# Modulated transformer block: attention, retention, gated merge and convolutional feed-forward

A Trainium2 kernel in Tile, and a series of changes to it. Each change is traced through the code, then its result is given.

The kernel keeps the 256 tokens transposed in `xT` and streams every weight matrix through `wpool` in chunks of up to 1024 columns, loaded by `load_split` on the sync queue or, for `w_ada`, by `ada` on the gpsimd queue. TensorE sums the products in eight one-bank PSUM tiles of tag `ps`. ScalarE and VectorE normalise, gate and evacuate them into 2 KiB tiles of tag `u`, of which `upool` holds 53. `ada` computes the modulation columns of `mod` with fused multiply-and-sum instructions on VectorE, interleaved with the matmul loops. The relative bias makes a round trip through the DRAM tile `bdram`, so that shifted rows can be read back and reversed into `bias`. All ordering follows from the tiles' accesses: a reader waits for its writer, and a new tile waits until every accessor of the slot's earlier tile is done.

## The inputs

The reference program's inputs, by name, type and shape:

~~~text
x: float32 [1, 256, 2048]
c: float32 [1, 2048]
w_ada: float32 [1, 2048, 12288]
b_ada: float32 [1, 12288]
norm1_g: float32 [1, 2048]
w_in: float32 [1, 2048, 13312]
q_norm_g: float32 [1, 128]
k_norm_g: float32 [1, 128]
rel_bias: float32 [32, 8]
ret_norm_g: float32 [1, 2048]
w_attn_br: float32 [1, 1024, 2048]
w_ret_br: float32 [1, 2048, 2048]
w_o: float32 [1, 2048, 2048]
norm2_g: float32 [1, 2048]
w_up: float32 [1, 2048, 11264]
conv_w: float32 [1, 3, 11264]
conv_b: float32 [1, 11264]
w_down: float32 [1, 5632, 2048]
~~~

## The kernel

This version passes the check below.

~~~python
import math
from contextlib import ExitStack
import numpy as np
import concourse.bass as bass
import concourse.tile as tile
from concourse import mybir
from concourse.masks import make_identity
from concourse._compat import with_exitstack
F32 = mybir.dt.float32
F32R = mybir.dt.float32
AF = mybir.ActivationFunctionType
ALU = mybir.AluOpType
AX = mybir.AxisListType
P = 128
D = 2048
S = 256
KC = D // P
HEADS = 8
FFN = 5632
FT = FFN // P
NADA = 6 * D // P
EPS = 1e-6
MASKED = -1e30
C_BADA = 0
C_G1 = C_BADA + NADA
C_G2 = C_G1 + KC
C_GR = C_G2 + KC
C_CW = C_GR + KC
C_CB = C_CW + 2 * FT * 3
C_GQ = C_CB + 2 * FT
C_GK = C_GQ + 1
N_SMALL = C_GK + 1
@with_exitstack
def block_kernel(ctx, tc, a, out):
    nc = tc.nc
    cpool = ctx.enter_context(tc.tile_pool(name="cpool", bufs=1))
    upool = ctx.enter_context(tc.tile_pool(name="upool", bufs=53))
    wpool = ctx.enter_context(tc.tile_pool(name="wpool", bufs=3))
    tpool = ctx.enter_context(tc.tile_pool(name="tpool", bufs=4))
    spool = ctx.enter_context(tc.tile_pool(name="spool", bufs=4))
    psum = ctx.enter_context(tc.tile_pool(name="psum", bufs=8, space=bass.MemoryType.PSUM))
    dpool = ctx.enter_context(tc.tile_pool(name="dpool", bufs=1, space=bass.MemoryType.DRAM))
    early = ExitStack()
    epool = early.enter_context(tc.tile_pool(name="epool", bufs=1))
    def unit(name, dt=F32, shape=(P, 2, S), pool=upool):
        return pool.tile(list(shape), dt, tag="u", name=name)
    def tmp(name, shape=(P, S)):
        return tpool.tile(list(shape), F32, tag="t", name=name)
    def small(name, w):
        return spool.tile([P, w], F32, tag="s", name=name)
    def bank(name):
        return psum.tile([P, 512], F32, tag="ps", name=name)
    crow = epool.tile([P, D], F32, name="crow")
    nc.sync.dma_start(crow, a["c"].to_broadcast([P, D]))
    xT = cpool.tile([P, KC, S], F32, name="xT")
    for q in range(4):
        nc.sync.dma_start(xT[:, 4 * q:4 * q + 4, :], a["xT"][:, 4 * q:4 * q + 4, :])
    sm = cpool.tile([P, N_SMALL], F32, name="sm")
    nc.sync.dma_start(sm, a["small"])
    ones = cpool.tile([P, P], F32, name="ones")
    nc.vector.memset(ones, 1.0)
    ident = cpool.tile([P, P], F32, name="ident")
    make_identity(nc, ident)
    eps = cpool.tile([P, 1], F32, name="eps")
    nc.vector.memset(eps, EPS)
    mod = cpool.tile([P, NADA], F32, name="mod")
    cosT = epool.tile([P, S], F32, name="cosT")
    sinT = epool.tile([P, S], F32, name="sinT")
    nc.scalar.activation(crow, crow, AF.Silu)
    def load_split(src, w, name):
        raw = wpool.tile([P, 1024], F32, tag="raw", name=f"raw_{name}", bufs=4)
        nc.sync.dma_start(raw[:, :w], src)
        return raw, raw
    def ada(jt):
        parts = small(f"adap_{jt}", 2)
        for h in range(2):
            t = wpool.tile([P, 1024], F32, tag="ada", name=f"ada_{jt}_{h}", bufs=3)
            nc.gpsimd.dma_start(t, a["w_ada"][jt, :, h * 1024:(h + 1) * 1024])
            nc.vector.scalar_tensor_tensor(t, t, 1.0, crow[:, h * 1024:(h + 1) * 1024],
                                           op0=ALU.mult, op1=ALU.mult, accum_out=parts[:, h:h + 1])
        nc.vector.scalar_tensor_tensor(mod[:, jt:jt + 1], parts[:, 0:1], parts[:, 1:2],
                                       sm[:, C_BADA + jt:C_BADA + jt + 1], op0=ALU.add, op1=ALU.add)
    def split_act(dst, src, shift=None):
        if shift is None:
            nc.scalar.copy(dst[:, 0], src)
            nc.vector.tensor_tensor(dst[:, 1], src, dst[:, 0].bitcast(F32), op=ALU.subtract)
        else:
            nc.scalar.activation(dst[:, 0], src, AF.Identity, bias=shift)
            nc.vector.scalar_tensor_tensor(dst[:, 1], src, shift, dst[:, 0].bitcast(F32),
                                           op0=ALU.add, op1=ALU.subtract)
    def mm3(ps, w_hi, w_lo, act, first, last, **kw):
        nc.tensor.matmul(ps, w_hi, act[:, 0], start=first, stop=last, **kw)
        pass
    def col_tile(ps, dram, acts, name):
        n = len(acts)
        for k0 in range(0, n, 8):
            m = min(8, n - k0)
            hi, lo = load_split(dram[:, k0 * P:(k0 + m) * P], m * P, f"{name}_{k0}")
            for k in range(m):
                s = slice(k * P, (k + 1) * P)
                mm3(ps, hi[:, s], lo[:, s], acts[k0 + k], k0 + k == 0, k0 + k == n - 1)
    def rstd_of(dst, src, n, scale):
        nc.scalar.activation(dst, src, AF.Sqrt, bias=eps, scale=scale)
        nc.vector.reciprocal(dst, dst)
    stat = bank("stat1")
    for q in range(8):
        sq = tmp(f"sq1_{q}", (P, 2, S))
        nc.scalar.activation(sq, xT[:, 2 * q:2 * q + 2, :], AF.Square)
        for k in range(2):
            nc.tensor.matmul(stat[:, :S], ones, sq[:, k, :], start=(q == 0 and k == 0),
                             stop=(q == 7 and k == 1))
    rstd = cpool.tile([P, S], F32, name="rstd")
    rstd_of(rstd, stat[:, :S], S, 1.0 / D)
    def norm_tile(k, g_col, shift0, scale0, name):
        am = small(f"am_{name}", 1)
        nc.vector.scalar_tensor_tensor(am, mod[:, scale0 + k:scale0 + k + 1], 1.0, sm[:, g_col + k:g_col + k + 1],
                                       op0=ALU.add, op1=ALU.mult)
        t = tmp(f"ht_{name}")
        nc.vector.scalar_tensor_tensor(t, xT[:, k, :], am, rstd, op0=ALU.mult, op1=ALU.mult)
        h = unit(f"h_{name}", F32R)
        split_act(h, t, mod[:, shift0 + k:shift0 + k + 1])
        return h
    rel = epool.tile([32, HEADS], F32, name="rel")
    nc.sync.dma_start(rel, a["rel_bias"])
    onehot = epool.tile([32, 383], F32, name="onehot")
    nc.sync.dma_start(onehot, a["onehot"])
    maskrow = epool.tile([HEADS, 383], F32, name="maskrow")
    nc.sync.dma_start(maskrow, a["maskrow"])
    psr = bank("psr")
    nc.tensor.matmul(psr[:HEADS, :383], rel, onehot, start=True, stop=True)
    brow = epool.tile([HEADS, 383], F32, name="brow")
    nc.vector.tensor_tensor(brow, psr[:HEADS, :383], maskrow, op=ALU.add)
    bdram = dpool.tile([HEADS, 383], F32, name="bdram")
    nc.sync.dma_start(bdram, brow)
    bias = []
    for h in range(HEADS):
        t = tmp(f"brev_{h}", (P, S))
        row = bdram[h:h + 1, :]
        nc.sync.dma_start(t, bass.AP(tensor=row.tensor, offset=row.offset, ap=[[1, P], [1, S]]))
        u = unit(f"bias_{h}", shape=(P, 384))
        nc.gpsimd.tensor_copy(u[:, P:], t[:, ::-1])
        nc.gpsimd.tensor_copy(u[:, :P], t[:, P - 1::-1])
        bias.append(u)
    g0 = [bank(f"g0_{b}") for b in range(8)]
    h1 = []
    for k in range(KC):
        ada(KC + k)
        ada(k)
        h = norm_tile(k, C_G1, 0, KC, f"1_{k}")
        h1.append(h)
        for half in range(2):
            hi, lo = load_split(a["w_qk"][k * P:(k + 1) * P, half * 1024:(half + 1) * 1024], 1024, f"qk_{k}_{half}")
            for j in range(8):
                n = half * 8 + j
                s = slice(j * P, (j + 1) * P)
                ps = g0[n // 2][:, (n % 2) * S:(n % 2 + 1) * S]
                nc.tensor.matmul(ps, hi[:, s], h[:, 0], start=(k == 0 and n % 2 == 0), stop=(k == KC - 1),
                                 skip_group_check=True)
                pass
    nc.sync.dma_start(cosT, a["cos"])
    nc.sync.dma_start(sinT, a["sin"])
    qk = []
    for b in range(8):
        raw = tmp(f"qkraw_{b}", (P, 512))
        nc.vector.tensor_copy(raw, g0[b])
        sq = tmp(f"qksq_{b}", (P, 512))
        nc.scalar.activation(sq, g0[b], AF.Square)
        st = bank(f"qkst_{b}")
        nc.tensor.matmul(st, ones, sq, start=True, stop=True)
        rs = tmp(f"qkrs_{b}", (P, 512))
        rstd_of(rs, st, 512, 1.0 / P)
        t = unit(f"qk_{b}", shape=(P, 512))
        g = C_GQ if b < 4 else C_GK
        nc.vector.scalar_tensor_tensor(t, raw, sm[:, g:g + 1], rs, op0=ALU.mult, op1=ALU.mult)
        qk.append(t)
    def qk_head(base, h):
        return qk[base + h // 2][:, (h % 2) * S:(h % 2 + 1) * S]
    def row_block(dram, name):
        ps = [bank(f"{name}_{t}") for t in range(2)]
        for c in range(8):
            hi, lo = load_split(dram[:, c * 1024:(c + 1) * 1024], 1024, f"{name}_{c}")
            for k in range(2):
                act = h1[2 * c + k]
                s = slice(k * 512, (k + 1) * 512)
                for t in range(2):
                    ts = slice(t * P, (t + 1) * P)
                    first, last = c == 0 and k == 0, c == 7 and k == 1
                    nc.tensor.matmul(ps[t], act[:, 0, ts], hi[:, s], start=first, stop=last)
                    pass
        us = [unit(f"{name}_u{i}") for i in range(2)]
        for t in range(2):
            for i in range(2):
                nc.scalar.copy(us[i][:, t, :], ps[t][:, i * S:(i + 1) * S])
        return us
    va = []
    for b in range(2):
        va += row_block(a["w_va"][b], f"va{b}")
    yaT = []
    def attention(h):
        ps = bank(f"sc_{h}")
        q, k = qk_head(0, h), qk_head(4, h)
        nc.tensor.matmul(ps[:, 0:P], q[:, 0:P], k[:, 0:P], start=True, stop=True)
        nc.tensor.matmul(ps[:, P:384], q[:, P:S], k, start=True, stop=True)
        lg = tmp(f"lg_{h}", (P, 384))
        nc.vector.scalar_tensor_tensor(lg, ps[:, :384], P ** -0.5, bias[h], op0=ALU.mult, op1=ALU.add)
        mx = small(f"mx_{h}", 2)
        nc.vector.tensor_reduce(mx[:, 0:1], lg[:, 0:P], axis=AX.X, op=ALU.max, negate=True)
        nc.vector.tensor_reduce(mx[:, 1:2], lg[:, P:384], axis=AX.X, op=ALU.max, negate=True)
        sums = small(f"sums_{h}", 2)
        nc.scalar.activation(lg[:, 0:P], lg[:, 0:P], AF.Exp, bias=mx[:, 0:1], accum_out=sums[:, 0:1])
        nc.scalar.activation(lg[:, P:384], lg[:, P:384], AF.Exp, bias=mx[:, 1:2], accum_out=sums[:, 1:2])
        rs = small(f"rsum_{h}", 2)
        nc.vector.reciprocal(rs, sums)
        nc.vector.tensor_scalar_mul(lg[:, 0:P], lg[:, 0:P], rs[:, 0:1])
        nc.vector.tensor_scalar_mul(lg[:, P:384], lg[:, P:384], rs[:, 1:2])
        pt = bank(f"pt_{h}")
        for i in range(3):
            nc.tensor.transpose(pt[:, i * P:(i + 1) * P], lg[:, i * P:(i + 1) * P], ident)
        pts = tmp(f"pts_{h}", (P, 384))
        nc.scalar.copy(pts, pt[:, :384])
        v = va[h // 2]
        hs = slice((h % 2) * P, (h % 2 + 1) * P)
        po = bank(f"po_{h}")
        nc.tensor.matmul(po[:, :S], v[:, 0, hs], pts[:, 0:S], start=True, stop=False)
        nc.tensor.matmul(po[:, P:S], v[:, 1, hs], pts[:, S:384], start=False, stop=True)
        y = unit(f"yaT_{h}", F32R)
        split_act(y, po[:, :S])
        yaT.append(y)
    qkr = []
    for b in range(8):
        ps = bank(f"qkr_{b}")
        for i in range(2):
            col_tile(ps[:, i * S:(i + 1) * S], a["w_col"][2 * b + i], h1, f"qkr{b}_{i}")
        sw = tmp(f"sw_{b}", (P, 2, S))
        psv = ps.rearrange("p (a t) -> p a t", a=2)
        nc.scalar.copy(sw[0:64], psv[64:128])
        nc.scalar.copy(sw[64:128], psv[0:64])
        t = unit(f"qkr_{b}")
        for i in range(2):
            nc.vector.tensor_tensor(t[:, i, :], psv[:, i, :], cosT, op=ALU.mult)
            nc.vector.tensor_tensor(sw[:, i, :], sw[:, i, :], sinT, op=ALU.mult)
        nc.vector.tensor_tensor(t, t, sw, op=ALU.add)
        qkr.append(t)
        attention(b)
        if b % 2 == 1:
            ada(2 * KC + b // 2)
    vr = []
    for b in range(4):
        vr += row_block(a["w_vr"][b], f"vr{b}")
    dec = []
    for h in range(HEADS):
        t = unit(f"dec_{h}", shape=(P, 384))
        nc.sync.dma_start(t, a["decay"][h])
        dec.append(t)
    yrT = []
    def retention(h, sg):
        q, k = qkr[h // 2][:, h % 2, :], qkr[4 + h // 2][:, h % 2, :]
        ps = bank(f"rs_{h}")
        nc.tensor.matmul(ps[:, 0:S], k[:, 0:P], q, start=True, stop=True)
        nc.tensor.matmul(ps[:, S:384], k[:, P:S], q[:, P:S], start=True, stop=True)
        st = tmp(f"st_{h}", (P, 384))
        nc.vector.tensor_tensor(st, ps[:, :384], dec[h], op=ALU.mult)
        py = bank(f"py_{h}")
        v = vr[h]
        nc.tensor.matmul(py[:, 0:S], st[:, 0:P], v[:, 0], start=True, stop=True)
        nc.tensor.matmul(py[:, S:512], st[:, P:S], v[:, 0], start=True, stop=False)
        nc.tensor.matmul(py[:, S:512], st[:, S:384], v[:, 1], start=False, stop=True)
        mv = small(f"mv_{h}", 4)
        for t in range(2):
            bs = small(f"bs_{h}_{t}", 6)
            nc.vector.bn_stats(bs, py[:, t * S:(t + 1) * S])
            nc.vector.bn_aggr(mv[:, 2 * t:2 * t + 2], bs)
        rs = small(f"rrs_{h}", 2)
        nc.scalar.activation(rs, mv.rearrange("p (t s) -> p t s", s=2)[:, :, 1], AF.Sqrt, bias=eps)
        nc.vector.reciprocal(rs, rs)
        yn = tmp(f"yn_{h}", (P, 2, S))
        for t in range(2):
            nc.vector.tensor_scalar(yn[:, t], py[:, t * S:(t + 1) * S], mv[:, 2 * t:2 * t + 1], rs[:, t:t + 1],
                                    op0=ALU.subtract, op1=ALU.mult)
        pt = bank(f"rpt_{h}")
        for e in range(2):
            for t in range(2):
                nc.tensor.transpose(pt[:, (2 * e + t) * P:(2 * e + t + 1) * P], yn[:, t, e * P:(e + 1) * P], ident)
        for e in range(2):
            t = tmp(f"yrt_{h}_{e}")
            nc.vector.scalar_tensor_tensor(t, pt[:, e * S:(e + 1) * S], sm[:, C_GR + 2 * h + e:C_GR + 2 * h + e + 1],
                                           sg[:, e], op0=ALU.mult, op1=ALU.mult)
            y = unit(f"yrT_{h}_{e}", F32R)
            split_act(y, t)
            yrT.append(y)
    for h in range(HEADS):
        ps = bank(f"gr_{h}")
        for i in range(2):
            col_tile(ps[:, i * S:(i + 1) * S], a["w_col"][16 + 2 * h + i], h1, f"gr{h}_{i}")
        sg = unit(f"sg_{h}")
        nc.scalar.activation(sg.rearrange("p a t -> p (a t)"), ps, AF.Silu)
        retention(h, sg)
        for i in range(4):
            ada(2 * KC + 4 + 4 * h + i)
    merged = []
    for n in range(KC):
        ps = bank(f"ya_{n}")
        col_tile(ps[:, 0:S], a["w_attn_br"][n], yaT, f"ya{n}")
        col_tile(ps[:, S:512], a["w_col"][32 + n], h1, f"ga{n}")
        sg = tmp(f"sga_{n}")
        nc.scalar.activation(sg, ps[:, S:512], AF.Sigmoid)
        if n % 2 == 0:
            mu = unit(f"m_{n}")
        m = mu[:, n % 2]
        nc.vector.tensor_tensor(m, ps[:, 0:S], sg, op=ALU.mult)
        merged.append(m)
        if n < 12:
            ada(2 * KC + 36 + n)
    mT = []
    for n in range(KC):
        ps = bank(f"yr_{n}")
        col_tile(ps[:, 0:S], a["w_ret_br"][n], yrT, f"yr{n}")
        col_tile(ps[:, S:512], a["w_col"][48 + n], h1, f"gb{n}")
        sg = tmp(f"sgb_{n}")
        nc.scalar.activation(sg, ps[:, S:512], AF.Sigmoid)
        t = tmp(f"myr_{n}")
        nc.vector.tensor_tensor(t, ps[:, 0:S], sg, op=ALU.mult)
        nc.vector.tensor_tensor(t, t, merged[n], op=ALU.add)
        u = unit(f"mT_{n}", F32R)
        split_act(u, t)
        mT.append(u)
        ada(5 * KC + n)
    ssq = cpool.tile([P, S], F32, name="ssq")
    for n in range(KC):
        ps = bank(f"o_{n}")
        col_tile(ps[:, 0:S], a["w_o"][n], mT, f"o{n}")
        nc.vector.scalar_tensor_tensor(xT[:, n, :], ps[:, 0:S], mod[:, 2 * KC + n:2 * KC + n + 1], xT[:, n, :],
                                       op0=ALU.mult, op1=ALU.add)
        if n == 0:
            nc.scalar.activation(ssq, xT[:, n, :], AF.Square)
        else:
            sq = tmp(f"sq2_{n}")
            nc.scalar.activation(sq, xT[:, n, :], AF.Square)
            nc.vector.tensor_tensor(ssq, ssq, sq, op=ALU.add)
    stat = bank("stat2")
    nc.tensor.matmul(stat[:, :S], ones, ssq, start=True, stop=True)
    rstd_of(rstd, stat[:, :S], S, 1.0 / D)
    h2 = [norm_tile(k, C_G2, 3 * KC, 4 * KC, f"2_{k}") for k in range(KC)]
    early.close()
    lpool = ctx.enter_context(tc.tile_pool(name="lpool", bufs=7))
    gT = []
    for f in range(FT):
        ps = bank(f"up_{f}")
        conv = []
        for i in range(2):
            col_tile(ps[:, i * S:(i + 1) * S], a["w_up"][2 * f + i], h2, f"up{f}_{i}")
            n = i * FT + f
            w = [sm[:, C_CW + 3 * n + j:C_CW + 3 * n + j + 1] for j in range(3)]
            u = tmp(f"cv_{f}_{i}")
            o = i * S
            nc.scalar.activation(u, ps[:, o:o + S], AF.Identity, bias=sm[:, C_CB + n:C_CB + n + 1], scale=w[2])
            nc.vector.scalar_tensor_tensor(u[:, 1:], ps[:, o:o + S - 1], w[1], u[:, 1:], op0=ALU.mult, op1=ALU.add)
            nc.vector.scalar_tensor_tensor(u[:, 2:], ps[:, o:o + S - 2], w[0], u[:, 2:], op0=ALU.mult, op1=ALU.add)
            conv.append(u)
        nc.scalar.activation(conv[1], conv[1], AF.Silu)
        nc.vector.tensor_tensor(conv[0], conv[0], conv[1], op=ALU.mult)
        u = unit(f"gT_{f}", F32R, pool=upool if f < FT - 7 else lpool)
        split_act(u, conv[0])
        gT.append(u)
    for n in range(KC):
        ps = bank(f"dn_{n}")
        col_tile(ps[:, 0:S], a["w_down"][n], gT, f"dn{n}")
        t = tmp(f"out_{n}")
        nc.vector.scalar_tensor_tensor(t, ps[:, 0:S], mod[:, 5 * KC + n:5 * KC + n + 1], xT[:, n, :],
                                       op0=ALU.mult, op1=ALU.add)
        nc.scalar.dma_start(out[n], t)
def _tables():
    f32 = np.float32
    half = P // 2
    freqs = np.power(f32(10000.0), -np.arange(half, dtype=f32) / f32(half)).astype(f32)
    ang = np.arange(S, dtype=f32)[None, :] * freqs[:, None]
    cos, sin = np.cos(ang).astype(f32), np.sin(ang).astype(f32)
    gamma = np.log1p(-np.power(2.0, -5.0 - np.arange(HEADS)))
    diff = np.arange(S)[None, :] - np.arange(P)[:, None]
    dec = np.where(diff >= 0, np.exp(gamma[:, None, None] * np.maximum(diff, 0)), 0.0) * P ** -0.5
    dec = np.concatenate([dec, dec[:, :, :P]], axis=2)
    dist = np.arange(383) - 127
    n = np.maximum(dist, 0)
    nf = np.maximum(n, 1).astype(f32)
    large = 16 + (np.log(nf / f32(16)) / f32(math.log(8.0)) * f32(16)).astype(np.int32)
    bucket = np.where(n < 16, n, np.minimum(large, 31))
    onehot = (np.arange(32)[:, None] == bucket[None, :]) & (dist >= 0)[None, :]
    mask = np.broadcast_to(np.where(dist >= 0, 0.0, MASKED), (HEADS, 383))
    return {
        "cos": np.concatenate([cos, cos]).astype(f32),
        "sin": np.concatenate([-sin, sin]).astype(f32),
        "decay": np.ascontiguousarray(dec.astype(f32)),
        "onehot": np.ascontiguousarray(onehot.astype(f32)),
        "maskrow": np.ascontiguousarray(mask.astype(f32)),
    }
def _col_tiles(w):
    k, n = w.shape
    return np.ascontiguousarray(
        w.reshape(k // P, P, n // P, P).transpose(2, 1, 0, 3)).reshape(n // P, P, k)
def _row_blocks(w):
    k, n = w.shape
    return np.ascontiguousarray(
        w.reshape(k // P, P, n // 512, 512).transpose(2, 1, 0, 3)).reshape(n // 512, P, k * 4)
def _cols(v):
    return np.asarray(v).reshape(-1, P).T
def kernel(x, c, w_ada, b_ada, norm1_g, w_in, q_norm_g, k_norm_g, rel_bias, ret_norm_g, w_attn_br, w_ret_br,
           w_o, norm2_g, w_up, conv_w, conv_b, w_down):
    import concourse.bacc as bacc
    from concourse.bass_utils import run_bass_kernel_spmd
    (x, c, w_ada, b_ada, norm1_g, w_in, q_norm_g, k_norm_g, rel_bias, ret_norm_g, w_attn_br, w_ret_br, w_o,
     norm2_g, w_up, conv_w, conv_b, w_down) = (np.asarray(v) for v in (
         x, c, w_ada, b_ada, norm1_g, w_in, q_norm_g, k_norm_g, rel_bias, ret_norm_g, w_attn_br, w_ret_br, w_o,
         norm2_g, w_up, conv_w, conv_b, w_down))
    wi = w_in[0]
    up = _col_tiles(w_up[0])
    arrays = {
        "xT": np.ascontiguousarray(x[0].T.reshape(KC, P, S).transpose(1, 0, 2)),
        "c": np.ascontiguousarray(c),
        "small": np.ascontiguousarray(np.concatenate([
            _cols(b_ada[0]), _cols(norm1_g[0]), _cols(norm2_g[0]), _cols(ret_norm_g[0]),
            conv_w[0].reshape(3, 2 * FT, P).transpose(2, 1, 0).reshape(P, -1), _cols(conv_b[0]),
            _cols(q_norm_g[0]), _cols(k_norm_g[0])], axis=1)),
        "w_ada": np.ascontiguousarray(w_ada[0].T).reshape(NADA, P, D),
        "w_qk": np.ascontiguousarray(wi[:, 0:2048]),
        "w_va": _row_blocks(wi[:, 2048:3072]),
        "w_vr": _row_blocks(wi[:, 5120:7168]),
        "w_col": _col_tiles(np.concatenate([wi[:, 3072:5120], wi[:, 7168:]], axis=1)),
        "rel_bias": np.ascontiguousarray(rel_bias),
        "w_attn_br": _col_tiles(w_attn_br[0]),
        "w_ret_br": _col_tiles(w_ret_br[0]),
        "w_o": _col_tiles(w_o[0]),
        "w_up": np.ascontiguousarray(np.stack([up[:FT], up[FT:]], axis=1)).reshape(2 * FT, P, D),
        "w_down": _col_tiles(w_down[0]),
        **_tables(),
    }
    nc = bacc.Bacc("TRN2", target_bir_lowering=False, num_devices=1)
    aps = {n: nc.dram_tensor(f"in_{n}", v.shape, mybir.dt.from_np(v.dtype), kind="ExternalInput").ap()
           for n, v in arrays.items()}
    out = nc.dram_tensor("out_T", (KC, P, S), F32, kind="ExternalOutput").ap()
    with tile.TileContext(nc) as tc:
        block_kernel(tc, aps, out)
    r = run_bass_kernel_spmd(nc, [{f"in_{n}": v for n, v in arrays.items()}], core_ids=[0])
    got = r.results[0]["out_T"]
    return np.ascontiguousarray(got.reshape(D, S).T)[None]
~~~

## The check

Each version is built for the chip and then run in the instruction-level simulator with its race detector on. The run must end, and the outputs must be finite and agree with the reference within bounds. A version can fail by a data race (a PSUM bank conflict among them), a semaphore race, a deadlock, NaN or inf, wrong values, a read of memory that it has not written, or a refusal by the build. The simulator fills memory that was never written with NaN and refuses most reads of bytes that still belong to an earlier tile. Tile gives a tile its slot at its first write; tiles of one tag take their slots in the order in which the code first writes them, while other ready work may be reordered; a deadlock over slots is found when the kernel is built.

## Change 1, to the kernel above

~~~diff
--- before.py
+++ after.py
@@ -7,7 +7,7 @@
 from concourse.masks import make_identity
 from concourse._compat import with_exitstack
 F32 = mybir.dt.float32
-F32R = mybir.dt.float32
+F32R = mybir.dt.float32r
 AF = mybir.ActivationFunctionType
 ALU = mybir.AluOpType
 AX = mybir.AxisListType
@@ -70,7 +70,11 @@
     def load_split(src, w, name):
         raw = wpool.tile([P, 1024], F32, tag="raw", name=f"raw_{name}", bufs=4)
         nc.sync.dma_start(raw[:, :w], src)
-        return raw, raw
+        hi = wpool.tile([P, 1024], F32R, tag="hi", name=f"hi_{name}")
+        nc.scalar.copy(hi[:, :w], raw[:, :w])
+        lo = wpool.tile([P, 1024], F32R, tag="lo", name=f"lo_{name}")
+        nc.vector.tensor_tensor(lo[:, :w], raw[:, :w], hi[:, :w].bitcast(F32), op=ALU.subtract)
+        return hi, lo
     def ada(jt):
         parts = small(f"adap_{jt}", 2)
         for h in range(2):
@@ -89,8 +93,9 @@
             nc.vector.scalar_tensor_tensor(dst[:, 1], src, shift, dst[:, 0].bitcast(F32),
                                            op0=ALU.add, op1=ALU.subtract)
     def mm3(ps, w_hi, w_lo, act, first, last, **kw):
-        nc.tensor.matmul(ps, w_hi, act[:, 0], start=first, stop=last, **kw)
-        pass
+        nc.tensor.matmul(ps, w_hi, act[:, 0], start=first, stop=False, **kw)
+        nc.tensor.matmul(ps, w_hi, act[:, 1], start=False, stop=False, **kw)
+        nc.tensor.matmul(ps, w_lo, act[:, 0], start=False, stop=last, **kw)
     def col_tile(ps, dram, acts, name):
         n = len(acts)
         for k0 in range(0, n, 8):
@@ -154,9 +159,10 @@
                 n = half * 8 + j
                 s = slice(j * P, (j + 1) * P)
                 ps = g0[n // 2][:, (n % 2) * S:(n % 2 + 1) * S]
-                nc.tensor.matmul(ps, hi[:, s], h[:, 0], start=(k == 0 and n % 2 == 0), stop=(k == KC - 1),
+                nc.tensor.matmul(ps, hi[:, s], h[:, 0], start=(k == 0 and n % 2 == 0), stop=False,
                                  skip_group_check=True)
-                pass
+                nc.tensor.matmul(ps, hi[:, s], h[:, 1], start=False, stop=False, skip_group_check=True)
+                nc.tensor.matmul(ps, lo[:, s], h[:, 0], start=False, stop=(k == KC - 1), skip_group_check=True)
     nc.sync.dma_start(cosT, a["cos"])
     nc.sync.dma_start(sinT, a["sin"])
     qk = []
@@ -185,8 +191,9 @@
                 for t in range(2):
                     ts = slice(t * P, (t + 1) * P)
                     first, last = c == 0 and k == 0, c == 7 and k == 1
-                    nc.tensor.matmul(ps[t], act[:, 0, ts], hi[:, s], start=first, stop=last)
-                    pass
+                    nc.tensor.matmul(ps[t], act[:, 0, ts], hi[:, s], start=first, stop=False)
+                    nc.tensor.matmul(ps[t], act[:, 1, ts], hi[:, s], start=False, stop=False)
+                    nc.tensor.matmul(ps[t], act[:, 0, ts], lo[:, s], start=False, stop=last)
         us = [unit(f"{name}_u{i}") for i in range(2)]
         for t in range(2):
             for i in range(2):
~~~

The change makes `F32R` `float32r`, has `load_split` produce separate `hi` and `lo` weight tiles, and replaces each single matmul in `mm3`, the `w_qk` loop and `row_block` by three products. Two things are to be checked: whether the pools, with the new `hi` and `lo` slots, still fit in SBUF, and whether the three products accumulate into one group under their `start` flags.

`wpool` defaults to 3 buffers, so `hi` and `lo`, at 1024 four-byte elements a tile, take 12,288 bytes per partition each. With `raw` (16,384) and `ada` (12,288) the pool needs 53,248. `upool` is 53 × 2,048 = 108,544, `cpool` 21,836, `tpool` 8,192, `spool` 96 and `epool` 14,868. The sum is 206,784. The Trainium skill's page "SBUF — State Buffer" leaves about 208 KiB, 212,992 bytes, so the pools fit. `lpool`, 14,336 bytes, opens after `early.close()` returns `epool`.

In `mm3` only the first product carries `start=first`; the other two add. In the `w_qk` loop `start` falls on even `n` at `k == 0`. By the Trainium skill's page "PSUM — Partial Sum Buffer" it clears the written bits of the whole 2 KiB bank, so the odd `n` overwrites clean columns and then adds. A second `col_tile` in a bank clears bits only, and the finished sums stay. In `row_block` each `ps[t]` is its own bank. Each of the three products pairs two `F32R` tiles, and each sum is one group.

Verdict: it passes the check.

Result: the version passed the check.

## Change 2, to the kernel above

~~~diff
--- before.py
+++ after.py
@@ -120,6 +120,25 @@
         h = unit(f"h_{name}", F32R)
         split_act(h, t, mod[:, shift0 + k:shift0 + k + 1])
         return h
+    g0 = [bank(f"g0_{b}") for b in range(8)]
+    h1 = []
+    for k in range(KC):
+        ada(KC + k)
+        ada(k)
+        h = norm_tile(k, C_G1, 0, KC, f"1_{k}")
+        h1.append(h)
+        for half in range(2):
+            hi, lo = load_split(a["w_qk"][k * P:(k + 1) * P, half * 1024:(half + 1) * 1024], 1024, f"qk_{k}_{half}")
+            for j in range(8):
+                n = half * 8 + j
+                s = slice(j * P, (j + 1) * P)
+                ps = g0[n // 2][:, (n % 2) * S:(n % 2 + 1) * S]
+                nc.tensor.matmul(ps, hi[:, s], h[:, 0], start=(k == 0 and n % 2 == 0), stop=False,
+                                 skip_group_check=True)
+                nc.tensor.matmul(ps, hi[:, s], h[:, 1], start=False, stop=False, skip_group_check=True)
+                nc.tensor.matmul(ps, lo[:, s], h[:, 0], start=False, stop=(k == KC - 1), skip_group_check=True)
+    nc.sync.dma_start(cosT, a["cos"])
+    nc.sync.dma_start(sinT, a["sin"])
     rel = epool.tile([32, HEADS], F32, name="rel")
     nc.sync.dma_start(rel, a["rel_bias"])
     onehot = epool.tile([32, 383], F32, name="onehot")
~~~

The change inserts, before `rel` is loaded, a second copy of the `g0` loop with three products per weight tile; the original loop stays after the bias code. Two things are to be checked: whether the `g0` that `qk` reads holds only the original loop's sums, and whether the inserted loop's `ps` and `u` slots are released in time for `psr` and the later tiles.

The original loop runs `g0 = [bank(f"g0_{b}") for b in range(8)]` and `h1 = []` again, so `qk` and all later code see eight new banks and sixteen new `h` tiles. In each new bank the first product, even `n` at `k == 0`, has `start` set. The Trainium skill's page "PSUM — Partial Sum Buffer" has this clear the written bits of the whole 2 KiB bank, so both column halves are overwritten before anything adds. The inserted sums, which count `raw` twice since `hi` and `lo` are one tile, never enter. `ada` and the `cosT` and `sinT` loads only rewrite equal values.

No line reads the inserted `g0`, so each bank is free after its 16 × 2 × 3 = 96 matmuls. Those read only `h` and `raw` tiles, which wait for neither `psr` nor `brev`. `psr` then takes a freed bank, and the second `g0` follows. In tag `u`, 16 inserted `h`, 8 `bias` and 16 new `h` make 40 of 53 slots, and each inserted `h` is freed by its own pass's matmuls.

Verdict: it passes the check.

Result: the version passed the check.

## Change 3, to the kernel above

~~~diff
--- before.py
+++ after.py
@@ -185,8 +185,9 @@
                 for t in range(2):
                     ts = slice(t * P, (t + 1) * P)
                     first, last = c == 0 and k == 0, c == 7 and k == 1
-                    nc.tensor.matmul(ps[t], act[:, 0, ts], hi[:, s], start=first, stop=last)
-                    pass
+                    nc.tensor.matmul(ps[t], act[:, 0, ts], hi[:, s], start=first, stop=False)
+                    nc.tensor.matmul(ps[t], act[:, 1, ts], hi[:, s], start=False, stop=False)
+                    nc.tensor.matmul(ps[t], act[:, 0, ts], lo[:, s], start=False, stop=last)
         us = [unit(f"{name}_u{i}") for i in range(2)]
         for t in range(2):
             for i in range(2):
~~~

The change replaces the single matmul in `row_block` by three, which add `act[:, 1]` with `hi` and `act[:, 0]` with `lo` to the same `ps[t]`. Two things are to be checked: whether `start=first` and `stop=last` still bracket one accumulation per `ps[t]`, and whether `lo` as `load_split` returns it holds only what `hi` leaves out.

For each `ps[t]` the loops now issue 8 × 2 × 3 = 48 matmuls. Only the first product at `c == 0 and k == 0` has `start` set, and only the third at `c == 7 and k == 1` has `stop`. `ps[0]` and `ps[1]` are separate banks, so neither start clears the other's bits. All 48 products add into one group.

`load_split` ends in `return raw, raw`, so `lo` is the same tile as `hi` and holds the whole weight, not a remainder. `act[:, 1]` is a float32 sum less its own float32 copy and adds nothing of weight. The third product, `act[:, 0, ts]` with `lo[:, s]`, therefore repeats the first, and `ps[t]` ends at twice the value matrix.

`row_block` fills both `va` and `vr`. In `retention` the statistics from `bn_stats` divide a common factor out of `py`. `attention` has no such step after `v`: `po` is doubled, then `yaT`, then the `w_attn_br` product that is gated into `merged`. The attention branch enters the sum at twice its weight, and the outputs are wrong.

Verdict: it gives wrong values.

Result: the version gave wrong values.

~~~text
output 0 (1, 256, 2048): relative error 2.275e-01 (under 2e-2 is asked for); farthest at (0, 94, 1596): 777.3528442382812 for 454.0281066894531
~~~

## Change 4, on top of change 1

~~~diff
--- before.py
+++ after.py
@@ -125,6 +125,25 @@
         h = unit(f"h_{name}", F32R)
         split_act(h, t, mod[:, shift0 + k:shift0 + k + 1])
         return h
+    g0 = [bank(f"g0_{b}") for b in range(8)]
+    h1 = []
+    for k in range(KC):
+        ada(KC + k)
+        ada(k)
+        h = norm_tile(k, C_G1, 0, KC, f"1_{k}")
+        h1.append(h)
+        for half in range(2):
+            hi, lo = load_split(a["w_qk"][k * P:(k + 1) * P, half * 1024:(half + 1) * 1024], 1024, f"qk_{k}_{half}")
+            for j in range(8):
+                n = half * 8 + j
+                s = slice(j * P, (j + 1) * P)
+                ps = g0[n // 2][:, (n % 2) * S:(n % 2 + 1) * S]
+                nc.tensor.matmul(ps, hi[:, s], h[:, 0], start=(k == 0 and n % 2 == 0), stop=False,
+                                 skip_group_check=True)
+                nc.tensor.matmul(ps, hi[:, s], h[:, 1], start=False, stop=False, skip_group_check=True)
+                nc.tensor.matmul(ps, lo[:, s], h[:, 0], start=False, stop=(k == KC - 1), skip_group_check=True)
+    nc.sync.dma_start(cosT, a["cos"])
+    nc.sync.dma_start(sinT, a["sin"])
     rel = epool.tile([32, HEADS], F32, name="rel")
     nc.sync.dma_start(rel, a["rel_bias"])
     onehot = epool.tile([32, 383], F32, name="onehot")
@@ -159,10 +178,9 @@
                 n = half * 8 + j
                 s = slice(j * P, (j + 1) * P)
                 ps = g0[n // 2][:, (n % 2) * S:(n % 2 + 1) * S]
-                nc.tensor.matmul(ps, hi[:, s], h[:, 0], start=(k == 0 and n % 2 == 0), stop=False,
+                nc.tensor.matmul(ps, hi[:, s], h[:, 0], start=(k == 0 and n % 2 == 0), stop=(k == KC - 1),
                                  skip_group_check=True)
-                nc.tensor.matmul(ps, hi[:, s], h[:, 1], start=False, stop=False, skip_group_check=True)
-                nc.tensor.matmul(ps, lo[:, s], h[:, 0], start=False, stop=(k == KC - 1), skip_group_check=True)
+                pass
     nc.sync.dma_start(cosT, a["cos"])
     nc.sync.dma_start(sinT, a["sin"])
     qk = []
@@ -386,7 +404,7 @@
     diff = np.arange(S)[None, :] - np.arange(P)[:, None]
     dec = np.where(diff >= 0, np.exp(gamma[:, None, None] * np.maximum(diff, 0)), 0.0) * P ** -0.5
     dec = np.concatenate([dec, dec[:, :, :P]], axis=2)
-    dist = np.arange(383) - 127
+    dist = 255 - np.arange(383)
     n = np.maximum(dist, 0)
     nf = np.maximum(n, 1).astype(f32)
     large = 16 + (np.log(nf / f32(16)) / f32(math.log(8.0)) * f32(16)).astype(np.int32)
~~~

The change inserts an earlier three-product copy of the `g0` loop, cuts the original loop to one product, and defines `dist` as `255 - np.arange(383)`. Two things are to be checked: whether the `g0` that `qk` reads is accurate enough from `hi` and `h[:, 0]` alone, and whether the reversed copies into `bias` place each query-key distance where `attention` expects it.

The original loop rebinds `g0` and `h1`, and its `start` at even `n` and `k == 0` clears each bank afresh, so `qk` reads only its own sums. No line reads the inserted banks, so they fall free for `psr`. The one product left drops `h[:, 1]` and `lo`, the remainders after `h[:, 0]` and `hi`. That is a rounding loss in q and k, not a lost term.

Entry i of `brow` now stands for distance 255 − i, and `t[p, s]` reads entry p + s of `bdram`. The copy `t[:, P - 1::-1]` puts s = 127 − j at column j, which gives 128 − p + j. `attention` needs p − j there. The value is never below 1, so `maskrow` masks nothing, and each of the first 128 queries sees all of keys 0 to 127, later ones included.

The copy `t[:, ::-1]` puts s = 255 − j at key j, which gives j − p where 128 + p − j is needed. Query 255, with p = 127, loses keys 0 to 126, and query 128 sees all 256. The softmax weights, and with them the outputs, are wrong.

Verdict: it gives wrong values.

Result: the version gave wrong values.

~~~text
output 0 (1, 256, 2048): relative error 2.363e-01 (under 2e-2 is asked for); farthest at (0, 151, 1596): 506.84210205078125 for 161.0004119873047
~~~
